# A change to a kernel

A Trainium2 kernel in Tile. Each change is traced through the code before it is run; then its result is given, and at the end why.

## The inputs

From the reference program:

~~~python
D_MODEL = 1024
BATCH = 1
SEQ = 256
DEPTH = 2
CHUNK = 64
Q_BLOCK = 128
ROPE_THETA = 500000.0
HEAD_DIM = 64
MLA_HEADS = 8
DIFF_HEADS = 4
FOX_HEADS = 4
D_MIX = (MLA_HEADS + DIFF_HEADS + FOX_HEADS) * HEAD_DIM
MLA_Q_RANK = 384
MLA_KV_RANK = 256
MLA_NOPE = 64
MLA_ROPE = 32
MLA_V = HEAD_DIM
DIFF_QK = HEAD_DIM // 2
DIFF_V = HEAD_DIM
DIFF_ROT = DIFF_QK // 4
DIFF_W = DIFF_HEADS * HEAD_DIM
FOX_W = FOX_HEADS * HEAD_DIM
IN_SPLITS = (MLA_Q_RANK, MLA_KV_RANK, MLA_ROPE,
             DIFF_W, DIFF_W, DIFF_W,
             FOX_W, FOX_W, FOX_W, FOX_HEADS)
IN_COLS = MLA_Q_RANK + MLA_KV_RANK + MLA_ROPE + 3 * DIFF_W + 3 * FOX_W + FOX_HEADS
N_EXPERTS = 16
N_GROUPS = 4
GROUP_SIZE = N_EXPERTS // N_GROUPS
TOP_K = 2
D_EXPERT = 512
DEEPNORM_ALPHA = (2 * DEPTH) ** 0.25
DEEPNORM_BETA = (8 * DEPTH) ** -0.25
LN_EPS = 1e-5
RMS_EPS = 1e-6
NEG_INF = -1e30
F32 = jnp.float32
DEPTH_2 = 1
QBLK = 128
EPS = 1e-6
REC_HEADS = 4
REC_DK = 128
REC_DV = 128
ATT_HEADS = 8
def setup_inputs(seed=0):
    out = dict(first_inputs(seed))
    for name, value in second_inputs(seed + 1).items():
        if name != "x":
            out[name + "_2"] = value
    return out
def setup_inputs(seed=0):
    import zlib
    import numpy as np
    out = dict(_drawn_inputs(seed))
    spreads = {}
    factors = {'mla_q_norm_g': 8.0,
     'mla_kv_norm_g': 3.451,
     'diff_lam_k1': 3.684,
     'diff_subln_g': 2.792,
     'norm1_g_2': 3.137,
     'norm2_g_2': 5.682,
     'lb_logits_2': 6.311,
     'rec_out_g_2': 8.0,
     'q_norm_g_2': 8.0,
     'k_norm_g_2': 8.0,
     'idx_k_norm_g_2': 3.944,
     'idx_k_norm_b_2': 5.08,
     'attn_out_g_2': 8.0,
     'b_rg_2': 6.687,
     'b_re_2': 8.0}
    for name, (base, spread) in spreads.items():
        noise = np.random.default_rng([zlib.crc32(name.encode()), seed]).standard_normal(out[name].shape)
        drawn = base * np.exp(spread * noise) if base else spread * noise
        out[name] = jnp.asarray(drawn.astype(out[name].dtype))
    for name, factor in factors.items():
        out[name] = (out[name] * factor).astype(out[name].dtype)
    return out
~~~

## The kernel

This version passes the check below. Parts that the changes do not touch are left out, as marked.

~~~python
import math
from contextlib import ExitStack
import numpy as np
import concourse.bass as bass
import concourse.tile as tile
from concourse import mybir
from concourse._compat import with_exitstack
F32 = mybir.dt.float32
F32R = mybir.dt.float32r
BF = mybir.dt.bfloat16
I32 = mybir.dt.int32
U8 = mybir.dt.uint8
# ... lines 13 to 15 left out
S = 256
D = 1024
P = 128
ALPHA = 4 ** 0.25
NEG = -1e30
# ... lines 21 to 27 stand in the diff
HALVES = (slice(0, P), slice(P, 3 * P))
class Net:
    NW = 10
    NB = 7
    NR = 5
    def __init__(self, ctx, tc, A, out, dbg=None, stop=None):
        self.tc, self.nc, self.A, self.out = tc, tc.nc, A, out
        self.dbg_aps, self.stop = dbg or {}, stop
        en = ctx.enter_context
        self.cp = en(tc.tile_pool(name="cp", bufs=1))
        self.wp = en(tc.tile_pool(name="wp", bufs=self.NW))
        self.rp = en(tc.tile_pool(name="rp", bufs=self.NR))
        self.bp = en(tc.tile_pool(name="bp", bufs=self.NB))
        self.mp = en(tc.tile_pool(name="mp", bufs=2))
        self.sp = en(tc.tile_pool(name="sp", bufs=4))
        self.pp = en(tc.tile_pool(name="pp", bufs=2, space=bass.MemoryType.PSUM))
        self.dp = en(tc.tile_pool(name="dp", bufs=1, space=bass.MemoryType.DRAM))
        en(tc.manual_schedule())
        self.flip = 0
    def ps(self, name, tag):
        return self.pp.tile([P, 512], F32, name=name, tag=tag)
    def big(self, shape, name, dt=F32):
        return self.bp.tile(shape, dt, name=name, tag="b")
    def m4(self, shape, name, dt=F32):
        return self.mp.tile(shape, dt, name=name, tag="m4", bufs=3)
    def m2(self, shape, name, dt=F32):
        return self.mp.tile(shape, dt, name=name, tag="m2", bufs=6)
    def m1(self, shape, name, dt=F32):
        return self.mp.tile(shape, dt, name=name, tag="m1", bufs=6)
    def rt(self, name):
        return self.mp.tile([P, S], F32, name=name, tag="rt", bufs=4)
# ... lines 59 to 61 left out
    def wload(self, src, shape, name, pool="w"):
        w = {"w": self.wp, "r": self.rp, "b": self.bp}[pool].tile([P] + list(shape), F32, name=name, tag=pool)
        self.nc.sync.dma_start(w, src)
        return w
    def evac(self, out, in_, scale=None, bias=None, eng=None):
        nc = self.nc
        if eng is None:
# ... lines 69 to 87 left out
    def consts(self):
        nc, A, cp = self.nc, self.A, self.cp
# ... lines 90 to 113 left out
    def consts2(self):
        nc, A, cp, c = self.nc, self.A, self.cp, self.c
# ... lines 116 to 123 left out
        for n, src in (("identb", ident), ("fmask", msk[:, 0:P]), ("cmask", msk[:, P:2 * P]), ("tri", msk[:, 2 * P:])):
# ... lines 125 to 151 left out
    def lambdas(self):
        nc, c, cp, sp = self.nc, self.c, self.cp, self.sp
        lam = self.lam.rearrange("p (l j d) -> p l j d", l=2, j=4)
        pr = sp.tile([P, 2, 2, 32], F32, name="lampr", bufs=1)
# ... lines 156 to 166 left out
    def ln_tile(self, srcs, xn_i, eps):
        st = self.stats()
# ... lines 169 to 171 left out
    def ln_apply(self, srcs, st, xn_i, eps, eng="av"):
        nc, sp = self.nc, self.sp
# ... lines 174 to 183 left out
    def to_T(self, xn, hT, g, b, i, tag="t"):
        nc = self.nc
        for k4 in range(2):
            pt = self.ps("pt", tag)
# ... lines 188 to 210 left out
    def proj(self, ps, w, hT, c0, m, nk=8):
# ... lines 212 to 225 left out
    def wahead(self, upto, eng=None):
        nc = self.nc
        while self.wi < min(upto, len(self.wq)):
            n, w, h = self.wq[self.wi]
            src = w[:, 2 * h:2 * h + 2, :]
# ... lines 231 to 244 left out
    def proj3(self, n, parts, outs, eng=None, tok=False):
# ... lines 246 to 260 left out
    def tok3(self, n, parts, outs, eng=None):
# ... lines 262 to 268 left out
    def unspill(self, ds, name):
        x = self.big([P, 2, D], name)
        for i, d in enumerate(ds):
            self.nc.sync.dma_start(x[:, i, :], d)
        return x
# ... lines 274 to 296 left out
    def softmax(self, sc, E):
        nc, sp = self.nc, self.sp
# ... lines 299 to 323 left out
    def pipe(self, units, filler, per=1.0, lag=2):
        n = len(units)
        due = 0.0
        for t in range(n + lag + 2):
# ... lines 328 to 334 left out
            for st, lg in ((3, lag + 2), (1, lag), (2, lag + 1)):
                u = t - lg
                if 0 <= u < n and units[u][st] is not None:
                    units[u][st]()
    def units(self, nheads, q, k, mask, v, finish, soft=None, norm=None):
        st = {}
        def mk(g):
            def fS():
                ps = self.ps("s", "s")
                self.scores(ps, q(g), k(g), mask)
                E = st["E", g] = self.m2([P, 384], "E")
                if soft is None:
# ... lines 347 to 349 left out
            def fT():
                st["PT", g] = self.transp(st.pop(("E", g)))
            def fV():
                po = self.ps("po", "o")
                self.pv(po, [(st.pop(("PT", h)), v(h, 0), v(h, 1)) for h in (g - 1, g)])
                st["f"] = finish(g // 2, po)
            def fN():
                norm(g // 2, st["f"])
            return fS, fT, fV if g % 2 == 1 else None, fN if norm is not None and g % 2 == 1 else None
        return [mk(g) for g in range(nheads)]
    def headnorm_a(self, po, g):
        nc = self.nc
        sq = self.m1([P, S], "hsq")
        nc.scalar.activation(sq, po, AF.Square)
        raw = self.m1([P, S], "hraw")
        nc.vector.tensor_scalar(raw, po, g, None, op0=ALU.mult)
        return sq, raw
    def headnorm_b(self, sq, raw, dst):
# ... lines 368 to 371 left out
        nc.gpsimd.tensor_tensor(dst, raw, r, op=ALU.mult)
    def to_tok(self, hT, x, i, scale, eng=None, tag="t"):
        v = x.rearrange("t (q k) -> t k q", k=8)
        for k4 in range(2):
            pt = self.ps("pxt", tag)
            for k in range(4):
                self.nc.tensor.transpose(pt[:, k * P:(k + 1) * P], hT[:, 4 * k4 + k, i * P:(i + 1) * P],
                                         self.c["ident"])
# ... lines 380 to 386 stand in the diff
        W = {}
        o = 0
        order = []
        for n, w in WIN_TILES:
            order.append((n, pw[:, o:o + 8 * w].rearrange("p (k f) -> p k f", k=8), [8, w]))
            o += 8 * w
        uq = self.A["p_uq"][l]
        order[3:3] = [("uqn", uq[:, :1536].rearrange("p (k f) -> p k f", k=3), [3, 512]),
                      ("uqr", uq[:, 1536:].rearrange("p (k f) -> p k f", k=3), [3, 256]),
# ... lines 396 to 405 stand in the diff
        sq, cq, ckv = comp[:, 0:3, :], comp[:, 3:6, :], comp[:, 6:8, :]
        def comp_out(pc, j, out, g):
            nc.scalar.activation(sq[:, j, :], pc, AF.Square)
            nc.vector.tensor_scalar(out, pc, g, None, op0=ALU.mult)
        def comp_norm(out, nch, n):
# ... lines 411 to 417 left out
        for j in range(2):
            pc = self.ps("pc", "a")
            self.proj(pc[:, :S], W["w0"], hT, j * P, P)
            comp_out(pc[:, :S], j, cq[:, j, :], qg[:, j:j + 1])
        xd = [self.spill(hT, i, ALPHA, f"xd{l}") for i in range(2)]
        pc = [self.ps("pc", "a") for j in range(2)]
        for _ in self.proj3("w1", parts, [(pc[j][:, :S], j * P, P, True) for j in range(2)]):
            pass
# ... lines 426 to 430 left out
        for _ in self.proj3("w2", parts, [(pk[0:36, :S], 128, 36, True), (pc[:, :S], 0, P, True)]):
            pass
        t1, t2 = self.rope(pk[0:32, :S], "m", 32, 16, 1.0)
        ffr = self.m1([P, S], "ffr")
# ... lines 435 to 441 left out
        f1, f2 = ffr, self.m1([P, S], "ffs")
# ... lines 443 to 451 left out
        dq, dk, dv, fv = (dall[:, j] for j in range(4))
        def diff_qk(n, dst, sc):
            pd = self.ps("pd", "a")
            yield from self.proj3(n, parts, [(pd[:, j * S:(j + 1) * S], j * P, P, j == 0) for j in range(2)])
            for j in range(2):
                t1, t2 = self.rope(pd[:, j * S:(j + 1) * S], "d", P, 4, sc)
                nc.gpsimd.tensor_tensor(dst[:, j, :], t1, t2, op=ALU.add)
            yield
        def tok(n, dst):
            pv = self.ps("ptok", "a")
            yield from self.tok3(n, parts, [(pv[:, i * S:(i + 1) * S], i, i == 0) for i in range(2)])
            self.evac(dst.rearrange("p i f -> p (i f)"), pv)
            yield
        fox = {}
        def fox_cum():
            QKf = fox["QKf"] = self.big([P, 2, 4, S], "QKf")
            pcu = self.ps("pcu", "a")
            nc.tensor.matmul(pcu[:, :S], c["sel4"][r4], f2[r4], start=True, stop=True)
            cum = self.m1([P, S], "cum")
            nc.vector.tensor_copy(cum, pcu[:, :S])
            au = c["aug"]
            for h in range(4):
                q = slice(h * 32, (h + 1) * 32)
                nc.gpsimd.tensor_scalar(QKf[64:96, 0, h, :], cum[q], au[q, 0:1], au[q, 1:2], op0=ALU.mult, op1=ALU.add)
                nc.gpsimd.tensor_scalar(QKf[64:96, 1, h, :], cum[q], au[q, 2:3], au[q, 3:4], op0=ALU.mult, op1=ALU.add)
        def fox_qk(n, t, sc):
            pd = self.ps("pfq", "a")
            yield from self.proj3(n, parts, [(pd[:, j * S:(j + 1) * S], j * P, P, j == 0) for j in range(2)])
            for j in range(4):
                h = slice(j % 2 * 64, j % 2 * 64 + 64)
                self.evac(fox["QKf"][0:64, t, j, :], pd[h, j // 2 * S:j // 2 * S + S], sc)
            yield
# ... lines 484 to 505 stand in the diff
        if l == 0:
            self.tables2()
        for j in range(2):
            pr = self.ps("pr", "o")
            self.proj(pr[:, :S], W["uqr"], cq, j * P, P, 3)
            t1, t2 = self.rope(pr[:, :S], "m", P, 16, 1.0)
# ... lines 512 to 514 left out
        for hp in range(4):
            pq = self.ps("pq", "s")
            self.proj(pq[:, :S], W["uqn"], cq, hp * P, P, 3)
# ... lines 518 to 520 left out
            self.proj(pk[:, :S], W["ukv"], ckv, hp * P, P, 2)
# ... lines 522 to 524 left out
        for i in range(2):
            pv = self.ps("pvm", "o")
            for k in range(2):
                nc.tensor.matmul(pv, ckv[:, k, i * P:(i + 1) * P], W["ukv"][:, k, 512:1024], start=(k == 0),
                                 stop=(k == 1))
            self.evac(vm[:, i].rearrange("p h e -> p (h e)"), pv)
        oT = self.big([P, 8, S], "oT")
        def fin_m(pair, po):
            self.evac(oT[:, pair, :], po[:, :S])
# ... lines 534 to 537 left out
        def mkd(u):
            hh, t = divmod(u, 2)
            hp, g = divmod(u, 4)
            def fS():
                ps = self.ps("sd", "s")
                q = slice(32 * g, 32 * g + 32)
                self.scores(ps, dq[q, hp, :], dk[q, hp, :], c["cmask"])
                E = dst_[u] = self.m2([P, 384], "E")
# ... lines 546 to 572 left out
        for _ in fill:
            pass
        self.dbg(f"oT{l}", oT)
        xt, wo = xt[0], W["wo"]
# ... lines 577 to 579 left out
        st = self.stats()
# ... lines 581 to 583 left out
        st = self.stats()
        for n in range(2):
            a = self.ps("pout", "s")
# ... lines 587 to 592 left out
    def stats(self):
        return self.sp.tile([P, 2, 6], F32, name="st")
# ... lines 595 to 598 left out
    def ln_rest(self, xt, i, st, xn, eng="av"):
# ... lines 600 to 609 left out
    def router1(self, pr):
        nc, c, sp = self.nc, self.c, self.sp
# ... lines 612 to 622 left out
        gs, m2, m3 = t([8], "r_gs"), t([8], "r_m2"), t([8], "r_m3")
        nc.vector.tensor_tensor(gs, hi[:, :, 0], hi[:, :, 1], op=ALU.max)
        nc.vector.tensor_tensor(m2, hi[:, :, 0], hi[:, :, 1], op=ALU.min)
        nc.vector.tensor_tensor(m3, lo[:, :, 0], lo[:, :, 1], op=ALU.max)
        nc.vector.tensor_tensor(m2, m2, m3, op=ALU.max)
        nc.vector.tensor_tensor(gs, gs, m2, op=ALU.add)
        mask, _ = self.pick(gs.rearrange("p (i g) -> p i g", i=2), bi)
        def gates():
# ... lines 631 to 637 left out
        return mask, gates
    def pick(self, gs, val):
        nc, c, sp = self.nc, self.c, self.sp
        t = lambda shape, name: sp.tile([P] + shape, F32, name=name, bufs=1)
# ... lines 642 to 661 left out
        nc.vector.tensor_tensor(gt, gt, eq, op=ALU.add)
        rk = t([2, 4], "p_rk")
        nc.vector.reduce_sum(rk, gt, axis=AX.X)
        nc.vector.tensor_scalar(rk, rk, 1.5, None, op0=ALU.is_lt)
        mask = t([2, 16], "p_mask")
# ... lines 667 to 691 stand in the diff
        mb = sp.tile([P, 2, 16], BF, name="m_b", bufs=1)
        nc.vector.tensor_copy(mb, mask)
        pp = self.ps("ppos", "o")
        nc.tensor.matmul(pp[:, 0:16], c["tri"], mb[:, 0, :], start=True, stop=True)
        nc.tensor.matmul(pp[:, 16:32], c["onesb"], mb[:, 0, :], start=True, stop=False)
        nc.tensor.matmul(pp[:, 16:32], c["tri"], mb[:, 1, :], start=False, stop=True)
        po1 = sp.tile([P, 2, 16], F32, name="m_po", bufs=1)
        nc.vector.tensor_tensor(po1, pp[:, :32].rearrange("p (i e) -> p i e", i=2), mask, op=ALU.mult)
        Gq, xT = {}, {}
        def onehot(q):
            G = Gq[q] = self.mp.tile([P, 2, 4, 64], F32R, name="G", tag="G", bufs=2)
            for i in range(2):
                nc.vector.tensor_tensor(
                    G[:, i], c["it1"][:, None, 0:64].to_broadcast([P, 4, 64]),
                    po1[:, i, 4 * q:4 * q + 4][:, :, None].to_broadcast([P, 4, 64]), op=ALU.is_equal)
        def gather(q):
            x = xT[q] = self.big([P, 8, 256], "xT")
            for k in range(8):
                pg = self.ps("pg", "st"[k % 2])
                n = 0
                for i in range(2):
                    for part in (hi, lo):
                        nc.tensor.matmul(pg[:, :256], part[:, i, k, :], Gq[q][:, i].rearrange("p e s -> p (e s)"),
                                         start=(n == 0), stop=(n == 3))
# ... lines 716 to 726 stand in the diff
        cnt = sp.tile([1, 1], F32, name="m_cnt", bufs=1)
# ... lines 728 to 781 stand in the diff
                order.sort(key=lambda t: t[1] // 2)
# ... lines 783 to 789 stand in the diff
                if colscale is None:
                    nc.scalar.activation(yh[:, s], py[n], AF.Copy, scale=ge)
                    nc.vector.scalar_tensor_tensor(yl[:, s], py[n], ge, yh[:, s].bitcast(F32), op0=ALU.mult,
                                                   op1=ALU.subtract)
                else:
                    yf = self.m2([P, 512], "yf")
# ... lines 796 to 815 stand in the diff
        with self.tc.If(v > 0):
            hT = self.big([P, 8, S], "ohT")
            for k in range(8):
                pt = self.ps("opt", "t")
                for i in range(2):
                    for n, part in enumerate(parts):
                        nc.tensor.matmul(pt[:, i * P:(i + 1) * P], part[:, i, k, :].bitcast(F32), c["ident"],
                                         start=(n == 0), stop=(n == 1))
                self.evac(hT[:, k, :], pt[:, :S], g[:, k:k + 1], b[:, k:k + 1])
            for e in range(16):
                for i in range(2):
                    pz = []
                    for n in range(2):
                        z = self.ps("oz", "a")
                        src = W(e)[n].rearrange("(p k) f -> p k f", k=8)
                        for k in range(8):
                            if k % 2 == 0:
                                w = self.m4([P, 2, 512], "ow")
                                nc.sync.dma_start(w, src[:, k:k + 2, :])
                            nc.tensor.matmul(z, hT[:, k, i * P:(i + 1) * P], w[:, k % 2, :], start=(k == 0),
                                             stop=(k == 7))
                        pz.append(z)
                    sil = self.m2([P, 512], "osil")
                    nc.scalar.activation(sil, pz[0], AF.Silu)
                    a = self.m2([P, 512], "oact")
                    nc.vector.tensor_mul(a, sil, pz[1])
# ... lines 842 to 844 left out
                    aT = self.m2([P, 4, P], "oaT")
                    nc.scalar.activation(aT.rearrange("p f t -> p (f t)"), pa, AF.Copy)
                    src = W(e)[2].rearrange("(c p) f -> p c f", p=P)
                    for n in range(2):
                        py = self.ps("opy", "o")
                        s = slice(n * 512, (n + 1) * 512)
                        for f in range(4):
                            if f % 2 == 0:
                                w = self.m4([P, 2, 512], "ow")
                                nc.sync.dma_start(w, src[:, f:f + 2, s])
                            nc.tensor.matmul(py, aT[:, f, :], w[:, f % 2, :], start=(f == 0), stop=(f == 3))
                        if colscale is None:
# ... lines 857 to 863 left out
    def prep2(self):
        nc, c, cp, sp = self.nc, self.c, self.cp, self.sp
# ... lines 866 to 899 left out
    def ada_loads(self, blocks):
        return [self.wload(self.A["p_ada"][b, k4].rearrange("p (k f) -> p k f", k=4), [4, 512], "wa")
                for b in blocks for k4 in range(2)]
    def ada(self, blocks, W, tag="t"):
        nc, c = self.nc, self.c
        def rows(j):
            pa = self.ps("pada", tag)
            for k4 in range(2):
                w = W[2 * j + k4]
                for k in range(4):
                    nc.tensor.matmul(pa[32 * k:32 * k + 32, :], c["cz"][:, 4 * k4 + k, :], w[:, k, :],
                                     start=(k4 == 0), stop=(k4 == 1), tile_position=(0, 32 * k), skip_group_check=True)
            part = self.m2([P, 512], "part")
            nc.scalar.activation(part, pa, AF.Copy)
            return part
        def column(b, part):
            seg, n = divmod(b, 2)
            pm = self.ps("pmc", tag)
            pv = part.rearrange("r (q k) -> r k q", k=8)
            h = slice(n * 64, (n + 1) * 64)
            for k in range(8):
                nc.tensor.matmul(pm[h, k:k + 1], pv[:, k, :], c["ones"][:, 0:1], start=True, stop=True,
                                 skip_group_check=True)
            o = self.mcol[h, seg, :]
            nc.vector.tensor_tensor(o, pm[h, 0:8], c["bada"][h, seg * 8:(seg + 1) * 8], op=ALU.add)
            if seg in (1, 4):
                nc.vector.scalar_tensor_tensor(o, o, 1.0, c["n1g" if seg == 1 else "n2g"][h, :], op0=ALU.add,
                                               op1=ALU.mult)
        for j, b in enumerate(blocks):
            part = rows(j)
            yield
            column(b, part)
        yield
    def row_bcast(self, seg, name):
# ... lines 934 to 936 left out
        for k4 in range(2):
            pb = self.ps("pgb", "t")
            for k in range(4):
                col = self.mcol[:, seg, 4 * k4 + k:4 * k4 + k + 1]
                nc.tensor.matmul(pb[:, k * P:(k + 1) * P], col.to_broadcast([P, P]), c["ident"], start=True, stop=True)
            self.evac(v[:, 4 * k4:4 * k4 + 4, :], pb.rearrange("t (k q) -> t k q", k=4), eng="a")
        return g
    def mixer2_loads(self):
        pw = self.A["p_w_in_2"]
        W = {}
        o = 0
# ... lines 948 to 954 stand in the diff
        for j in range(2):
            self.nc.scalar.activation(sq[:, 4 * j:4 * j + 4, t], hT[:, 4 * j:4 * j + 4, t], AF.Square)
    def rms2(self, hT, sq, parts, fill):
        nc, c = self.nc, self.c
        hi, lo = parts
        xa = sq
        pss = self.ps("pss2", "o")
        r = self.m1([P, S], "r2n")
# ... lines 963 to 968 left out
        next(fill)
# ... lines 970 to 978 left out
    def mixer2(self, xT, hT, W):
        nc, c, sp = self.nc, self.c, self.sp
        xd = []
        bg = []
        def tick():
            while bg and next(bg[0], self) is self:
                bg.pop(0)
        def proj2(n, ps):
            for _ in self.proj3(n, hT, [(ps[:, j * S:(j + 1) * S], j * P, P, j == 0) for j in range(2)]):
# ... lines 988 to 995 left out
        def ik_p():
# ... lines 997 to 1005 left out
            def steps():
# ... lines 1007 to 1128 left out
        def proj_tok(n, dst, eng=None):
# ... lines 1130 to 1153 left out
        fill = fill_qk()
# ... lines 1155 to 1164 left out
        def lev_d(lv):
            cc = LEVELS[lv]
# ... lines 1167 to 1173 left out
        def lev_e(lv):
            cc = LEVELS[lv]
# ... lines 1176 to 1182 left out
        def lev_m(lv):
            cc = LEVELS[lv]
# ... lines 1185 to 1187 left out
        def lev_p(lv):
            M = Ms.pop(lv)
            cc = LEVELS[lv]
# ... lines 1191 to 1212 left out
        for _ in fill:
# ... lines 1214 to 1233 left out
        def cross_p():
            M = Ms.pop("x")
# ... lines 1236 to 1240 left out
        def rec_a(h):
            po = self.ps("por", "o")
            v = slice(h * P, (h + 1) * P)
            nc.tensor.matmul(po[:, 0:128], ri[:, 0, v], atd[:, 0, h], start=True, stop=False, skip_group_check=True)
            nc.tensor.matmul(po[:, 128:256], ri[:, 0, v], atx[:, h], start=False, stop=False, skip_group_check=True)
            nc.tensor.matmul(po[:, 128:256], ri[:, 1, v], atd[:, 1, h], start=False, stop=True, skip_group_check=True)
            s2 = hs[h] = self.m1([P, S], "rsq")
# ... lines 1248 to 1256 left out
        def soft(g, ps, E):
            if g + 2 < 8:
                tt(g + 2)
            T = TT.pop(g)
# ... lines 1261 to 1263 left out
            self.normalise(E, r)
        def fin(pair, po):
            return self.headnorm_a(po[:, :S], c["aog"][:, pair:pair + 1])
        def nrm(pair, f):
            self.headnorm_b(*f, attT[:, pair, :])
# ... lines 1269 to 1280 stand in the diff
            cross_d()
            r = proj_tok("ri", ri)
            next(r)
            yield
            cross_m()
            lev_p(6)
            yield
            next(r)
            yield
            cross_p()
            yield
            rec_a(0)
            rec_a(1)
            yield
# ... lines 1295 to 1298 left out
            yield
            gb[1] = self.row_bcast(2, "g1b")
            yield
# ... lines 1302 to 1304 left out
            yield
            acc.extend(self.ps("pout", "a") for n in range(2))
            for cc in range(4):
                for n in range(2):
                    omm(acc[n], 0, n, cc, cc + 1)
                yield
        fill = fill_r()
        self.pipe(un, fill, PER2)
# ... lines 1313 to 1318 stand in the diff
        for n in range(2):
            omm(acc[n], 0, n, 4, 8)
        def res(i, accs, xn):
            ss = sp.tile([P, 2], F32, name="ss")
            for n in range(2):
                s = slice(n * 512, (n + 1) * 512)
                t = self.m2([P, 512], "gm")
                nc.vector.tensor_mul(t, accs[n], g1b[:, s])
                nc.vector.tensor_add(xt[:, i, s], xt[:, i, s], t)
                nc.scalar.activation(t, xt[:, i, s], AF.Square, accum_out=ss[:, n:n + 1])
            ve = sp.tile([P, 1], F32, name="ve")
            nc.vector.tensor_tensor(ve, ss[:, 0:1], ss[:, 1:2], op=ALU.add)
            nc.vector.tensor_scalar(ve, ve, 1.0 / D, 1e-6, op0=ALU.mult, op1=ALU.add)
            rs = sp.tile([P, 1], F32, name="rs")
            nc.gpsimd.tensor_tensor(rs, ve, c["mhalf"], op=ALU.pow)
            for n in range(2):
                self.evac(xn[:, i, :, n * 64:(n + 1) * 64],
                          xt[:, i, n * 512:(n + 1) * 512].rearrange("t (q k) -> t k q", k=8), rs, None, "av"[n])
        xn = self.big([P, 2, 8, P], "xn3")
        res(0, acc, xn)
# ... lines 1339 to 1341 left out
        pr = self.ps("prt", "o")
        for n in range(2):
            a = self.ps("pout", "s")
            omm(a, 1, n, 0, 8)
            acc1.append(a)
            if n == 0:
                self.to_T(xn[:, 0], h3T, a2, b2, 0)
                self.router_mm(h3T, c["w20"], 20, pr, 0)
        res(1, acc1, xn)
        self.to_T(xn[:, 1], h3T, a2, b2, 1)
        self.router_mm(h3T, c["w20"], 20, pr, 1)
        return xt, xn, h3T, pr, g2b
    def router2(self, pr):
        nc, c, sp = self.nc, self.c, self.sp
        t = lambda shape, name: sp.tile([P] + shape, F32, name=name, bufs=1)
        lg = t([2, 20], "r_lg")
        nc.vector.tensor_tensor(lg, pr[:, :40].rearrange("p (i e) -> p i e", i=2),
# ... lines 1359 to 1361 left out
        def gates():
# ... lines 1363 to 1381 left out
        return mask, gates
    def hparts(self):
        return self.big([P, 8, S], "hhi", F32R), self.big([P, 8, S], "hlo", F32R)
    def parts(self):
        return self.big([P, 2, 8, P], "xhi", F32R), self.big([P, 2, 8, P], "xlo", F32R)
    def run(self):
        c, A, nc = self.c if hasattr(self, "c") else None, self.A, self.nc
# ... lines 1389 to 1391 left out
        W = self.mixer_loads(0)
        hT, hp = self.ln_in()
        self.consts2()
        self.rope_tables()
        self.lambdas()
        self.prep2()
        nc.scalar.preload_act_table_set(TABLES)
# ... lines 1399 to 1406 stand in the diff
            def mid(xn):
                h1.append(self.big([P, 8, S], "h1T"))
                self.to_T(xn[:, 0], h1[0], g, b, 0)
                pr.append(self.ps("prt", "o"))
                self.router_mm(h1[0], c["rw"], 16, pr[0], 0)
                h1.append(self.parts())
                self.split(xn, h1[1], 0)
            xn = self.mixer(l, hT, hp, W, fill, mid)
            h1T, pr = h1[0], pr[0]
            next(fill, None)
            self.to_T(xn[:, 1], h1T, g, b, 1)
            yacc = self.big([P, 2, D], "yacc")
            self.to_tok(h1T, yacc[:, 0, :], 0, ALPHA, "a", "s")
            self.router_mm(h1T, c["rw"], 16, pr, 1)
            self.dbg(f"h1T{l}", h1T)
            parts = h1[1]
# ... lines 1423 to 1429 stand in the diff
                if i == 0 and n == 0:
                    xn2.append(self.big([P, 2, 8, P], "xn2"))
                if n == 0:
                    sts.append(self.stats())
                nc.vector.bn_stats(sts[i][:, n, :], yacc[:, i, n * 512:(n + 1) * 512])
                if n == 1:
                    self.ln_rest(yacc, i, sts[i], xn2[0], "aa" if i == 0 else "av")
            self.moe(parts, g, b, mask, gates, We, yacc, None, last, fill)
            Wa = self.ada_loads(ADA_TR[l])
            W = self.mixer_loads(1) if l == 0 else self.mixer2_loads()
            fill = self.ada(ADA_TR[l], Wa, "s")
            hT = self.big([P, 8, S], "h2T")
            next(fill, None)
            if l == 0:
                hp = self.hparts()
                self.wstream([(n, W[n]) for n in WSTREAM])
                for i in range(2):
                    self.to_T(xn2[0][:, i], hT, c["ln2_g", l], c["ln2_b", l], i, "ta"[i])
                    self.hl_tile(hT, hp, i)
                    next(fill, None)
                self.wahead(2)
            else:
                sq = self.big([P, 8, S], "sq2")
                self.wstream([(n, W[n]) for n, _ in WIN2_TILES])
# ... lines 1454 to 1458 left out
                self.rms2(hT, sq, hp, fill)
            for _ in fill:
                pass
        xt, xn, h3T, pr, g2b = self.mixer2(hT, hp, W)
        self.dbg("x1", xt)
        self.dbg("h3T", h3T)
        parts = self.parts()
        for i in range(2):
            self.split(xn, parts, i)
        mask, gates = self.router2(pr)
        We = lambda e: (A["w1_2"][0, e], A["w3_2"][0, e], A["w2_2"][0, e])
# ... lines 1470 to 1474 left out
def kernel_body(ctx, tc, A, out, dbg=None, stop=None):
# ... lines 1476 to 1519 left out
    for i, cc in enumerate(LEVELS):
# ... lines 1521 to 1527 left out
def host_layout(inp):
# ... lines 1529 to 1581 left out
    parts = []
# ... lines 1583 to 1592 left out
def kernel(**inputs):
# ... lines 1594 to 1596 left out
    arrays, A = {}, {}
    for name, a in host_layout({n: np.asarray(v) for n, v in inputs.items()}).items():
        arrays[f"in_{name}"] = a
        A[name] = nc.dram_tensor(f"in_{name}", a.shape, mybir.dt.from_np(a.dtype), kind="ExternalInput").ap()
# ... lines 1601 to 1605 left out
~~~

## The check

Each version is built for the chip and then run in the instruction-level simulator with its race detector on. The run must end, and the outputs must be finite and agree with the reference within bounds. A version can fail by a data race, a semaphore race, a deadlock, NaN or inf, wrong values, a read of memory that it has not written, or a refusal by the build. The simulator fills memory that was never written with NaN and refuses most reads of bytes that still belong to an earlier tile. Tile gives a tile its slot at its first write; tiles of one tag take their slots in the order in which the code first writes them, while other ready work may be reordered; a deadlock over slots is found when the kernel is built.

## Change 1, to the kernel above

~~~diff
--- before.py
+++ after.py
@@ -21,7 +21,10 @@
 PI2 = 2 * math.pi
 TABLES = "natural_log_exp_and_others"
 WPOOL = 3
-MOE_POOLS = "wwwwwwwwrwrb"
+OUT_POOLS, OUT_FIRST, OUT_LAST = "wwrr", (0, 1), (2, 3)
+FILL = ("qkvcfghxoAoAoo", "qkvcfghxoAoAoo")
+MOE_FIRST = 13
+MOE_POOLS = "wwwwwrwwwrwb"
 PER, ADA, PER2 = 1.1, 2, 1.5
 ADA_MX, ADA_TR = (range(0, 4), range(6, 10)), (range(4, 6), range(10, 12))
 LEVELS = (1, 2, 4, 8, 16, 32, 64)
@@ -380,7 +383,7 @@
             self.evac(v[:, 4 * k4:4 * k4 + 4, :], pt.rearrange("t (k q) -> t k q", k=4), scale, eng=eng)
     def out_mm(self, acc, oT, w, i, n, c0, c1):
         for cc in range(c0, c1):
-            self.nc.tensor.matmul(acc, oT[:, cc, i * P:(i + 1) * P], w[cc // 2][:, cc % 2, n * 512:(n + 1) * 512],
+            self.nc.tensor.matmul(acc, oT[:, cc, i * P:(i + 1) * P], w[cc][:, n * 512:(n + 1) * 512],
                                   start=(cc == 0), stop=(cc == 7), skip_group_check=True)
     def mixer_loads(self, l):
         pw = self.A["p_w_in"][l]
@@ -396,10 +399,17 @@
                       ("ukv", self.A["p_ukv"][l].rearrange("p (k f) -> p k f", k=2), [2, 1024])]
         for n, src, shape in order:
             W[n] = self.wload(src, shape, "w_" + n)
-        W["wo"] = self.out_loads(self.A["p_w_out"][l])
+        W["ada"] = self.ada_loads(ADA_MX[l])
+        W["wo"] = self.out_loads(self.A["p_w_out"][l], OUT_FIRST)
         return W
-    def out_loads(self, src):
-        return [self.wload(src[j].rearrange("p (c f) -> p c f", c=2), [2, 1024], "w_o") for j in range(4)]
+    def out_loads(self, src, js):
+        t = []
+        for j in js:
+            v = src[j].rearrange("p (c f) -> p c f", c=2)
+            d = 2 if OUT_POOLS[j] == "r" else 1
+            w = [self.wload(v[:, i * 2 // d:(i + 1) * 2 // d, :], [2 // d, 1024], "w_o", OUT_POOLS[j]) for i in range(d)]
+            t += [x[:, f, :] for x in w for f in range(2 // d)]
+        return t
     def mixer(self, l, hT, parts, W, ada, mid):
         nc, c = self.nc, self.c
         comp = self.big([P, 8, S], "comp")
@@ -484,22 +494,28 @@
         acc = []
         xt = []
         def filler():
-            yield from diff_qk("dq", dq, 32 ** -0.5)
-            yield from diff_qk("dk", dk, 1.0)
-            yield from tok("dv", dv)
-            fox_cum()
-            yield
-            yield from fox_qk("fq", 0, 0.125)
-            yield from fox_qk("fk", 1, None)
-            yield from tok("fv", fv)
-            xt.append(self.unspill(xd, "xres"))
-            acc.extend(self.ps("pout", "a") for n in range(2))
-            for cc in range(4):
-                for n in range(2):
-                    self.out_mm(acc[n], oT, W["wo"], 0, n, cc, cc + 1)
-                yield
-                if cc < ADA:
-                    next(ada)
+            steps = {"q": lambda: diff_qk("dq", dq, 32 ** -0.5), "k": lambda: diff_qk("dk", dk, 1.0),
+                     "v": lambda: tok("dv", dv), "f": lambda: fox_qk("fq", 0, 0.125),
+                     "g": lambda: fox_qk("fk", 1, None), "h": lambda: tok("fv", fv)}
+            cc = 0
+            for step in FILL[l]:
+                if step in steps:
+                    yield from steps[step]()
+                elif step == "c":
+                    fox_cum()
+                    yield
+                elif step == "x":
+                    xt.append(self.unspill(xd, "xres"))
+                    W["wo"] += self.out_loads(self.A["p_w_out"][l], OUT_LAST)
+                elif step == "A":
+                    next(ada, None)
+                    yield
+                else:
+                    if not acc:
+                        acc.extend(self.ps("pout", "a") for n in range(2))
+                    for n in range(2):
+                        self.out_mm(acc[n], oT, W["wo"], 0, n, cc, cc + 1)
+                    cc += 1
                     yield
         fill = filler()
         comp_norm(ckv, 2, 256)
@@ -667,25 +683,29 @@
         nc.vector.tensor_tensor(mask.rearrange("p i (g j) -> p i g j", g=4), ing4,
                                 rk[:, :, None, :].to_broadcast([P, 2, 4, 4]), op=ALU.mult)
         return mask, xs
-    def moe_loads(self, W, pr):
-        wg, wu, wd = {}, {}, {}
-        for n, dst in ((0, wg), (1, wu)):
-            for k4 in range(2):
-                for e in range(2):
-                    src = W(2 * pr + e)[n].rearrange("(p k) f -> p k f", k=8)
-                    dst[e, k4] = self.wload(src[:, 4 * k4:4 * k4 + 4, :], [4, 512], "we", MOE_POOLS[4 * n + 2 * k4 + e])
-        for h in range(2):
-            for e in range(2):
-                src = W(2 * pr + e)[2].rearrange("(c p) f -> p c f", p=P)
-                pool = MOE_POOLS[8 + 2 * h + e]
-                if pool == "r":
-                    t = [self.wload(src[:, f:f + 1, :], [1, 1024], "wd", pool) for f in (2 * h, 2 * h + 1)]
+    def moe_loads(self, W):
+        order = [x for pr in range(7) for x in ((pr, 0), (pr, 1), (pr - 1, 2)) if x[0] >= 0]
+        order += [(6, 2), (7, 0), (7, 1), (7, 2)]
+        seq = [(pr, n, e, h) for pr, n in order for h in range(2) for e in range(2)]
+        w = {}
+        def load(upto):
+            if isinstance(upto, tuple):
+                upto = 4 * order.index(upto) + 4
+            for j in range(len(w), upto):
+                pr, n, e, h = seq[j]
+                src = W(2 * pr + e)[n]
+                if n < 2:
+                    src, m, name = src.rearrange("(p k) f -> p k f", k=8)[:, 4 * h:4 * h + 4, :], 4, "we"
                 else:
-                    w = self.wload(src[:, 2 * h:2 * h + 2, :], [2, 1024], "wd", pool)
-                    t = [w[:, f:f + 1, :] for f in range(2)]
-                for f in range(2):
-                    wd[e, 2 * h + f] = t[f][:, 0, :]
-        return wg, wu, wd
+                    src, m, name = src.rearrange("(c p) f -> p c f", p=P)[:, 2 * h:2 * h + 2, :], 2, "wd"
+                pool = MOE_POOLS[j % len(MOE_POOLS)]
+                d = 2 if pool == "r" else 1
+                t = [self.wload(src[:, i * m // d:(i + 1) * m // d, :], [m // d, src.shape[2]], name, pool)
+                     for i in range(d)]
+                w[seq[j]] = [x[:, k, :] for x in t for k in range(m // d)]
+        def use(pr, n):
+            return [w[pr, n, e, 0] + w[pr, n, e, 1] for e in range(2)]
+        return load, use
     def moe(self, parts, g, b, mask, gates_fn, W, yacc, colscale, last, fill=iter(())):
         nc, c, sp = self.nc, self.c, self.sp
         hi, lo = parts
@@ -716,11 +736,6 @@
                         n += 1
                 self.evac(x[:, k, :], pg[:, :256], g[:, k:k + 1], b[:, k:k + 1], "av"[k % 2])
         onehot(0)
-        gather(0)
-        for _ in fill:
-            pass
-        gates = gates_fn()
-        nc.scalar.preload_act_table_set("silu_and_others")
         pc = self.ps("pcnt", "o")
         nc.tensor.matmul(pc[0:1, 0:16], c["onesb"][:, 0:1], mb[:, 0, :], start=True, stop=False)
         nc.tensor.matmul(pc[0:1, 0:16], c["onesb"][:, 0:1], mb[:, 1, :], start=False, stop=True)
@@ -728,54 +743,64 @@
         nc.vector.reduce_max(cnt, pc[0:1, 0:16], axis=AX.X)
         flag = sp.tile([1, 1], I32, name="m_flag", bufs=1)
         nc.vector.tensor_scalar(flag, cnt, 64.5, None, op0=ALU.is_gt)
+        gather(0)
+        for _ in fill:
+            pass
+        gates = gates_fn()
+        nc.scalar.preload_act_table_set("silu_and_others")
         gov = sp.tile([P, 2, 16], F32, name="m_gov", bufs=1)
         nc.gpsimd.tensor_scalar(gov, po1, 64.5, None, op0=ALU.is_gt)
         nc.gpsimd.tensor_tensor(gov, gov, gates, op=ALU.mult)
         gt17 = sp.tile([P, 2, 17], F32, name="m_g17", bufs=1)
         nc.vector.tensor_copy(gt17[:, :, 0:16], gates)
         nc.vector.tensor_copy(gt17[:, :, 16:17], c["tid"][:, :, None])
-        loads = {0: self.moe_loads(W, 0)}
-        for pr in range(8):
-            q, o = pr // 2, (pr % 2) * 128
-            x, G = xT[q], Gq[q]
-            wg, wu, wd = loads.pop(pr)
-            pgu = []
-            for dst in (wg, wu):
-                pz = self.ps("pz", "a")
-                for k in range(8):
-                    for e in range(2):
-                        nc.tensor.matmul(pz[64 * e:64 * e + 64, :], x[:, k, o + 64 * e:o + 64 * e + 64],
-                                         dst[e, k // 4][:, k % 4, :], start=(k == 0), stop=(k == 7),
-                                         skip_group_check=True)
-                pgu.append(pz)
+        load, use = self.moe_loads(W)
+        load(MOE_FIRST)
+        self.overflow(parts, g, b, W, flag, gov, yacc, colscale)
+        load((0, 2))
+        st = [{} for _ in range(8)]
+        def expand(pr, n):
+            x, o = xT[pr // 2], (pr % 2) * 128
+            pz = self.ps("pz", "a")
+            w = use(pr, n)
+            for k in range(8):
+                for e in range(2):
+                    nc.tensor.matmul(pz[64 * e:64 * e + 64, :], x[:, k, o + 64 * e:o + 64 * e + 64], w[e][k],
+                                     start=(k == 0), stop=(k == 7), skip_group_check=True)
+            if n == 0:
+                sil = st[pr]["sil"] = self.m2([P, 512], "sil")
+                nc.scalar.activation(sil, pz, AF.Silu)
+                if pr == 7 and colscale is None:
+                    nc.scalar.preload_act_table_set(TABLES)
+            else:
+                a = st[pr]["a"] = self.m2([P, 512], "act")
+                nc.vector.tensor_mul(a, st[pr].pop("sil"), pz)
+        def slots(pr):
+            G = Gq[pr // 2]
             p17 = self.ps("p17", "o")
             for i in range(2):
                 nc.tensor.matmul(p17[:, 0:17], G[:, i, 2 * (pr % 2):2 * (pr % 2) + 2, :].bitcast(F32), gt17[:, i, :],
                                  start=(i == 0), stop=(i == 1))
             s17 = sp.tile([P, 17], F32, name="m_s17", bufs=2)
             nc.vector.tensor_copy(s17, p17[:, 0:17])
-            GT = self.m1([P, S], "GT", F32R)
+            GT = st[pr]["GT"] = self.m1([P, S], "GT", F32R)
             nc.vector.tensor_scalar(GT, c["it1"], s17[:, 16:17], None, op0=ALU.is_equal)
-            ge = sp.tile([P, 1], F32, name="m_ge", bufs=2)
+            ge = st[pr]["ge"] = sp.tile([P, 1], F32, name="m_ge", bufs=3)
             for e in range(2):
                 nc.gpsimd.tensor_scalar(ge[64 * e:64 * e + 64], s17[64 * e:64 * e + 64, 2 * pr + e:2 * pr + e + 1],
                                         1.0, None, op0=ALU.mult)
-            sil = self.m2([P, 512], "sil")
-            nc.scalar.activation(sil, pgu[0], AF.Silu)
-            if pr == 7 and colscale is None:
-                nc.scalar.preload_act_table_set(TABLES)
-            a = self.m2([P, 512], "act")
-            nc.vector.tensor_mul(a, sil, pgu[1])
-            if pr % 2 == 0 and pr < 6:
-                onehot(q + 1)
-                gather(q + 1)
+        def turn(pr):
+            a = st[pr].pop("a")
             pa = self.ps("pa", "t")
             for f in range(4):
                 nc.tensor.transpose(pa[:, f * P:(f + 1) * P], a[:, f * P:(f + 1) * P], c["ident"])
-            aT = self.m2([P, 4, P], "aT")
+            aT = st[pr]["aT"] = self.m2([P, 4, P], "aT")
             nc.scalar.activation(aT.rearrange("p f t -> p (f t)"), pa, AF.Copy)
+        def shrink(pr):
+            aT, ge, w = st[pr].pop("aT"), st[pr].pop("ge"), use(pr, 2)
             yh = self.m4([P, D], "yh", F32R)
             yl = self.m4([P, D], "yl", F32R)
+            st[pr]["y"] = yh, yl
             py = [self.ps("py", "o") for n in range(2)]
             order = [(n, f) for n in range(2) for f in range(4)]
             if pr == 7:
@@ -783,7 +808,7 @@
             for n, f in order:
                 for e in range(2):
                     nc.tensor.matmul(py[n][64 * e:64 * e + 64, :], aT[:, f, 64 * e:64 * e + 64],
-                                     wd[e, f][:, n * 512:(n + 1) * 512], start=(f == 0), stop=(f == 3),
+                                     w[e][f][:, n * 512:(n + 1) * 512], start=(f == 0), stop=(f == 3),
                                      skip_group_check=True)
             for n in range(2):
                 s = slice(n * 512, (n + 1) * 512)
@@ -796,20 +821,44 @@
                     nc.vector.scalar_tensor_tensor(yf, py[n], ge, colscale[:, s], op0=ALU.mult, op1=ALU.mult)
                     nc.scalar.activation(yh[:, s], yf, AF.Copy)
                     nc.vector.tensor_tensor(yl[:, s], yf, yh[:, s].bitcast(F32), op=ALU.subtract)
+        def scatter(pr):
+            GT = st[pr].pop("GT")
+            ys = st[pr].pop("y")
             for i in range(2):
                 for n in range(2):
                     s = slice(n * 512, (n + 1) * 512)
                     pt = self.ps("psc", "s")
-                    for y in (yh, yl):
-                        nc.tensor.matmul(pt, GT[:, i * P:(i + 1) * P], y[:, s], start=y is yh, stop=y is yl,
+                    for j, y in enumerate(ys):
+                        nc.tensor.matmul(pt, GT[:, i * P:(i + 1) * P], y[:, s], start=(j == 0), stop=(j == 1),
                                          skip_group_check=True)
                     nc.vector.tensor_tensor(yacc[:, i, s], yacc[:, i, s], pt, op=ALU.add)
                     if pr == 7:
                         last(i, n)
-            if pr + 1 < 8:
-                loads[pr + 1] = self.moe_loads(W, pr + 1)
-            if pr == 1:
-                self.overflow(parts, g, b, W, flag, gov, yacc, colscale)
+        for pr in range(7):
+            expand(pr, 0)
+            if pr > 1:
+                scatter(pr - 2)
+            if pr > 0:
+                turn(pr - 1)
+            expand(pr, 1)
+            slots(pr)
+            if pr % 2 == 0 and pr < 6:
+                onehot(pr // 2 + 1)
+            if pr > 0:
+                shrink(pr - 1)
+            if pr % 2 == 0 and pr < 6:
+                gather(pr // 2 + 1)
+            load((pr + 1, 2))
+        turn(6)
+        scatter(5)
+        shrink(6)
+        expand(7, 0)
+        scatter(6)
+        expand(7, 1)
+        slots(7)
+        turn(7)
+        shrink(7)
+        scatter(7)
     def overflow(self, parts, g, b, W, flag, gov, yacc, colscale):
         nc, c = self.nc, self.c
         v = nc.values_load(flag[0:1, 0:1], min_val=0, max_val=1)
@@ -948,7 +997,7 @@
         for n, w in WIN2_TILES:
             W[n] = self.wload(pw[:, o:o + 8 * w].rearrange("p (k f) -> p k f", k=8), [8, w], "w2_" + n)
             o += 8 * w
-        W["wo"] = self.out_loads(self.A["p_w_out_2"])
+        W["wo"] = self.out_loads(self.A["p_w_out_2"], OUT_FIRST)
         return W
     def square2(self, hT, sq, i):
         t = slice(i * P, (i + 1) * P)
@@ -1269,12 +1318,11 @@
         hv = lambda t, h: t[64 * (h % 2):64 * (h % 2) + 64, h // 2, :]
         un = self.units(8, lambda h: hv(aqk[:, 0], h), lambda h: hv(aqk[:, 1], h), wkb,
                         lambda h, j: av[:, j, h * 64:(h + 1) * 64], fin, soft, nrm)
-        wo = W["wo"]
         acc, gb = [], {}
         def omm(a, i, n, c0, c1):
             for cc in range(c0, c1):
                 src = sg if cc < 4 else attT
-                nc.tensor.matmul(a, src[:, cc % 4, i * P:(i + 1) * P], wo[cc // 2][:, cc % 2, n * 512:(n + 1) * 512],
+                nc.tensor.matmul(a, src[:, cc % 4, i * P:(i + 1) * P], W["wo"][cc][:, n * 512:(n + 1) * 512],
                                  start=(cc == 0), stop=(cc == 7), skip_group_check=True)
         def fill_r():
             lev_m(6)
@@ -1313,6 +1361,7 @@
         for _ in fill:
             pass
         xt = self.unspill(xd, "xtok")
+        W["wo"] += self.out_loads(self.A["p_w_out_2"], OUT_LAST)
         g1b, g2b = gb[1], gb[2]
         self.dbg("rec", sg)
         self.dbg("att", attT)
@@ -1399,8 +1448,7 @@
         self.wstream([(n, W[n]) for n in WSTREAM])
         self.wahead(2)
         for l in range(2):
-            Wa = self.ada_loads(ADA_MX[l])
-            fill = self.ada(ADA_MX[l], Wa)
+            fill = self.ada(ADA_MX[l], W["ada"])
             h1 = []
             g, b = c["ln1_g", l], c["ln1_b", l]
             pr = []
@@ -1423,7 +1471,7 @@
             self.split(xn, parts, 1)
             mask, gates = self.router1(pr)
             self.to_tok(h1T, yacc[:, 1, :], 1, ALPHA, "a", "s")
-            next(fill)
+            next(fill, None)
             We = lambda e: (A["exp_w_gate"][l, e], A["exp_w_up"][l, e], A["exp_w_down"][l, e])
             xn2, sts = [], []
             def last(i, n):
~~~

### Trace

1. The hunks in order.
- Constants: `OUT_POOLS`, `FILL`, `MOE_FIRST = 13`, and `MOE_POOLS` reordered.
- `out_mm`: `w` indexed by `cc`.
- `mixer_loads`: ada loads before the first half of wo; `out_loads(src, js)` uses tags w and r.
- `filler`: steps driven by `FILL`, late wo loads at "x".
- `moe_loads`: one stream of 96 loads over tags w, r, b.
- `moe`: count matmul (PSUM "o") before `gather(0)`, overflow before pair 0, and expand/slots/turn/shrink/scatter pipelined across pairs; `m_ge` gets bufs=3.
- Mixer2: late wo loads. `run`: `W["ada"]`, `next(fill, None)`.

2. wo contents. `OUT_FIRST` gives j=0,1, d=1: one [2,1024] tile each, split into entries cc 0..3. `OUT_LAST` gives j=2,3, d=2: slices `v[:, 0:1, :]` and `v[:, 1:2, :]`, entries cc 4..7. Old `w[cc // 2][:, cc % 2, ...]` named the same data. In the mixer `W["wo"] +=` runs at "x", and the filler uses only cc 0..3; `for _ in fill` precedes `wo = W["wo"]`. In mixer2 the addition precedes `omm(acc[n], 0, n, 4, 8)`. Each entry is filled before its reader is traced.

3. Filler order. "qkvcfghx" is the old sequence; "oAoAoo" gives four out steps and two ada steps, as `cc < ADA` with ADA=2 gave. cc runs 0,1,2,3. Four blocks allow five yields of ada: two here, two in `run`, rest in `moe`. Equal.

4. Can the sync queue lock in mixer loads? Tag w has 10 slots. `order` has the printed three inserted tiles plus `WIN_TILES`; the names read are w0, w1, w2, dq, dk, dv, fq, fk, fv, so 12. Then ada 8, wo 2: 22. The last needs 12 releases, exactly the mixer weights, all finished by step "h". The unspill and the four r loads stand behind it and are first read after "x". The first "A" reads tiles 12,13, which need 4 releases. FIFO order holds.

5. At start-up the ada tiles now sit before `ln_in` and `consts2` in the code. Could a constant's DMA sit on sync behind them? Old code already put 16 loads against 10 slots before both, so an input load of `ln_in` behind them would never have run. For `consts2` the queue of its DMAs is in lines left out; masks behind 22 loads would need the fv release, which is interleaved with scores using `cmask`. Nothing printed places them on sync, so this remains unproved rather than found.

6. MoE stream order. `order` is (0,0),(0,1),(1,0),(1,1),(0,2),(2,0),(2,1),(1,2)..., (6,0),(6,1),(5,2),(6,2),(7,0),(7,1),(7,2): 24 entries, 96 loads. Consumption: pr=0 expands (0,0),(0,1); pr=1 expands (1,0),(1,1), then shrink(0); pr=6 expands (6,0),(6,1), shrink(5); tail shrink(6), (7,0),(7,1),(7,2). Identical order, so FIFO releases feed FIFO loads.

7. Are the data loaded before use is traced? `load((0,2))` reaches 4*4+4=20, covering (0,0),(0,1). End of pr=0: `load((1,2))` has index 7, so 32, covering (1,0) to (1,2). End of pr=5: (6,2) has index 20, so 84. End of pr=6: (7,2) gives 96. Each `use` finds its key. For n<2, h0 and h1 give k 0..3 and 4..7; for n=2, f 0,1 and 2,3. The shapes for r are [2,512] or [1,1024], both 4096 bytes, the old size; a w or b tile is 8192 bytes.

8. Could the If block deadlock? Its DMAs follow 13 loads on sync. j=0..12 contains w at 0-4, 6-8, 10, 12: 10 w tiles; r at 5 and 9: 4 tiles of 5; b at 11: one. Ten w tiles need only earlier mixer and ada tiles released, and `for _ in fill` has drained before. Nothing waits on expand. Load 13 (an eleventh w) comes after the block. That closes it. `flag`, `gov`, `gates` and the Silu table preload precede it too; `yacc` is written by `to_tok` first, and addition order is immaterial.

9. Tag b, 7 slots. In overflow: hi, lo, yacc, xT0, load 11, ohT: 6. End of pr=0: hi, lo, yacc, xT0, xT1, load 11, load 23: 7, with ohT released. `gather(2)` at pr=2: xT0 ended in expand(1,1), load 11 in expand(1,0), load 23 in expand(2,0); live hi, lo, yacc, xT1, load 35, xT2: 6. End: yacc, xT3, loads 83 and 95, xn2, plus hi and lo at most: 7. No cycle appears.

10. r slots: the third r item, j=17, needs two tiles with one free, so it waits for j=5, in (0,1), consumed by `expand(0, 1)`. Items in front of it, w at 13..16, wait on expand(0,0). Its readers (idx 4, shrink(0)) come later. Closed.

11. Other tags. m4 bufs=3: scatter(pr-2) is traced before shrink(pr-1), and in the tail scatter(5), shrink(6), scatter(6), shrink(7), so one pair of yh and yl is live at a time. m2 bufs=6: sil(pr), act(pr-1), aT(pr-1) fit. G bufs=2: `onehot(2)` at pr=2 follows slots(1), the last reader of G0, and slots(2) still has G1. m1 GT: three live of 6. `m_ge` lives from slots(pr) to shrink(pr), crossing one slots call, so 3 suffice. `m_s17` is local.

12. PSUM: tags a, s, t, o with two banks each. p17 takes one "o" bank, then both py; p17 is read by a vector copy traced before shrink. In `moe` ppos and pcnt use "o" in turn, both read before p17. The Trainium skill says a bank shared by two engines at once raises PSUM_COLLISION; each tile holds its own bank and Tile generates the waits. `start=(j == 0), stop=(j == 1)` equals the old `y is yh` form. Between ACT and PE, the ACT stream Silu(pr), aT(pr-1), yh(pr-1), gather copies depends on earlier PE work, and PE waits on earlier evacuations: no loop between the two.

13. Table switches: `preload_act_table_set(TABLES)` after the pair 7 Silu is, in the printed lines of `moe`, followed by Copy only, which the Trainium skill lists as filler present in every set. Shrink(6) precedes it.

14. Weighing: the riskiest new access is the overflow's DMAs queued behind 13 prefetches, closed by the ten w slots and `load(MOE_FIRST)` standing before the If. The remaining doubt is the queue of the unseen constant loads and unseen users of tag r. The printed lines show no fault, so a pass is forecast.

Verdict before the run: it passes the check (chance of passing: 77 in 100).

### Result

The version passed the check.

## Why change 1 passed

A near version deadlocked:

~~~text
DeadlockException: Deadlock detected!
Tile osil_2242 (needed by I-2158, BassTileConditionalBlock from kernel.py::857) is waiting for a slot of tag 'm2' of pool 'mp' (bufs=6); only 1 of that tag's slots is held (by act_2092), but this control-flow block can't start until as many are free as its body uses.
If the tiles on a line above must be live at the same time, raise bufs= for their tag or give some of them another tag.
  line 1643, in kernel: with tile.TileContext(nc) as tc:
~~~

From that version to this one (the hunks that bear on the fault; 13 others are left out):

~~~diff
--- before.py
+++ after.py
@@ -747,12 +755,13 @@
         nc.vector.tensor_copy(gt17[:, :, 0:16], gates)
         nc.vector.tensor_copy(gt17[:, :, 16:17], c["tid"][:, :, None])
-        loads = self.moe_loads(W)
-        wgu, wdn = {}, {}
-        wgu[0], wgu[1], wdn[0] = next(loads), next(loads), next(loads)
+        load, use = self.moe_loads(W)
+        load(MOE_FIRST)
+        self.overflow(parts, g, b, W, flag, gov, yacc, colscale)
+        load((0, 2))
         st = [{} for _ in range(8)]
         def expand(pr, n):
             x, o = xT[pr // 2], (pr % 2) * 128
             pz = self.ps("pz", "a")
-            w = wgu[pr][n]
+            w = use(pr, n)
             for k in range(8):
                 for e in range(2):
@@ -826,12 +835,11 @@
                     if pr == 7:
                         last(i, n)
-        for pr in range(8):
+        for pr in range(7):
             expand(pr, 0)
-            if pr > 2:
+            if pr > 1:
                 scatter(pr - 2)
             if pr > 0:
                 turn(pr - 1)
             expand(pr, 1)
-            wgu.pop(pr)
             slots(pr)
             if pr % 2 == 0 and pr < 6:
@@ -841,13 +849,13 @@
             if pr % 2 == 0 and pr < 6:
                 gather(pr // 2 + 1)
-            if pr == 1:
-                scatter(0)
-                self.overflow(parts, g, b, W, flag, gov, yacc, colscale)
-            if pr < 7:
-                if pr < 6:
-                    wgu[pr + 2] = next(loads)
-                wdn[pr + 1] = next(loads)
+            load((pr + 1, 2))
+        turn(6)
+        scatter(5)
+        shrink(6)
+        expand(7, 0)
+        scatter(6)
+        expand(7, 1)
+        slots(7)
         turn(7)
-        scatter(6)
         shrink(7)
         scatter(7)
~~~

The riskiest move is `self.overflow(...)`, whose body writes `osil`, `oact` and `oaT` from tag `m2` (bufs=6). The message states the deciding rule: a control-flow block cannot start until as many slots are free as its body uses.

In the near version the block stood at `if pr == 1:`, after `scatter(0)`. By then `expand(1, 1)` had written an `act` tile, and its reader, `turn(1)`, came only in the pass of pr=2, behind the block. The message shows one `m2` slot held by `act_2092`, with `osil_2242` waiting. The block waited for that release while the release lay behind the block.

Here `self.overflow(...)` stands straight after `load(MOE_FIRST)`, before `st` is built and before any `expand`, so no `sil`, `act` or `aT` exists. The `part` tiles of `ada` are finished too, since `for _ in fill` drains them earlier. The first kernel also ran the block at `pr == 1`, but there the same pass had already transposed its `act` and used its `aT`.

The prefetch in front of the block fits as well: 13 entries take ten `w` tiles of 10, four `r` of 5 and one `b`. That the moved call alone cures the near version was not run separately.

On a chip. No chip run of this version is shown, and a pass in the simulator leaves that open.

The trace in hindsight. The forecast was right. Step 8 came nearest: it placed the block before every expand and counted the ten `w` tiles correctly. It never counted the slots the block's own body needs in `m2`, and step 11 counted `m2` only for sil, act and aT, so the near version's fault was closed by position and not by the rule.

Step 11 is false in "three live of 6": `scatter(pr - 2)` pops its `GT` before `slots(pr)`, so two are live.

Step 5 rested on left-out lines; the pass settles that no load order there deadlocks the build. Step 13's "followed by Copy only" also rested on the left-out body of `ln_rest`, which `last` calls. The doubt in step 14 about unseen users of tag r is settled for the build.

To carry over. When a software pipeline is laid around a Tile `If` block, list each tag its body uses and check that no tile of those tags is written before the block and last read after it, if the body needs that slot.
